# A change to a kernel

A Trainium2 kernel in raw Bass. Each change is traced through the code before it is run; then its result is given, and at the end why.

## The inputs

From the reference program:

~~~python
D_MODEL = 1024
BATCH = 1
SEQ = 256
DEPTH = 2
EPS = 1e-6
NEG_INF = -1e30
FORCE_SCORE = 1e9
HEAD_DIM = 64
ATT_SCALE = HEAD_DIM ** -0.5
NSA_HEADS = 8
NSA_KV_GROUPS = 2
NSA_HPG = NSA_HEADS // NSA_KV_GROUPS
CMP_LEN = 32
CMP_STRIDE = 16
CMP_HIDDEN = 2 * HEAD_DIM
SEL_LEN = 64
SEL_TOPN = 16
WINDOW = 512
NSA_QBLOCK = 64
SB_HEADS = 8
SB_QBLOCK = 128
NSA_Q_W = NSA_HEADS * HEAD_DIM
NSA_KV_W = NSA_KV_GROUPS * HEAD_DIM
NSA_GATE_W = 3 * NSA_HEADS
SB_W = SB_HEADS * HEAD_DIM
ATT_SPLIT_W = [NSA_Q_W] + [NSA_KV_W] * 6 + [NSA_GATE_W] + [SB_W] * 3
ATT_IN_W = sum(ATT_SPLIT_W)
ATT_OUT_W = NSA_Q_W + SB_W
HGRN_EXPAND = 128
HGRN_HEADS = D_MODEL // HGRN_EXPAND
HGRN_DK = HGRN_EXPAND
HGRN_W = HGRN_HEADS * HGRN_DK
HGRN_DV = D_MODEL // HGRN_HEADS
HGRN_CHUNK = 64
REC_IN_W = 2 * HGRN_W + 2 * HGRN_HEADS * HGRN_DV
MOE_GROUPS = 4
MOE_EPG = 8
MOE_EXPERTS = MOE_GROUPS * MOE_EPG
MOE_TOPK = 2
MOE_FF = 256
N_ATT = (DEPTH + 1) // 2
N_REC = DEPTH // 2
~~~

The reference program's inputs, by name, type and shape:

~~~text
x: float32 [1, 256, 1024]
norm_mix: float32 [2, 1024]
norm_ffn: float32 [2, 1024]
att_w_in: float32 [1, 1024, 2840]
att_w_out: float32 [1, 1024, 1024]
cmp_pe_k: float32 [1, 32, 64]
cmp_w1_k: float32 [1, 2048, 128]
cmp_w2_k: float32 [1, 128, 64]
cmp_pe_v: float32 [1, 32, 64]
cmp_w1_v: float32 [1, 2048, 128]
cmp_w2_v: float32 [1, 128, 64]
rec_w_in: float32 [1, 1024, 4096]
rec_lb_logits: float32 [2, 1024]
rec_gnorm: float32 [1, 128]
rec_w_out: float32 [1, 1024, 1024]
moe_w_grp: float32 [2, 1024, 4]
moe_b_grp: float32 [2, 4]
moe_w_exp: float32 [2, 1024, 32]
moe_b_exp: float32 [2, 32]
moe_w_gate: float32 [2, 32, 1024, 256]
moe_w_up: float32 [2, 32, 1024, 256]
moe_w_down: float32 [2, 32, 256, 1024]
final_norm: float32 [1024]
~~~

## The kernel

This version passes the check below. Parts that the changes do not touch are left out, as marked.

~~~python
from contextlib import ExitStack
import concourse.bass as bass
from concourse import mybir
F32 = mybir.dt.float32
F32R = mybir.dt.float32r
I32 = mybir.dt.int32
ALU = mybir.AluOpType
ACT = mybir.ActivationFunctionType
AX = mybir.AxisListType
P = 128
T = 256
TT = T // P
D = 1024
KD = D // P
NL = 2
EPS = 1e-6
NEG = -1e30
DH = 64
NSA_H, NSA_G = 8, 2
HPG = NSA_H // NSA_G
SB_H = 8
CMP_LEN, CMP_STRIDE = 32, 16
NC = (T - CMP_LEN) // CMP_STRIDE + 1
LP = CMP_LEN // 2
GELU_A, GELU_B = 0.7978845608028654, 0.044715
RH, RK, RV, CH = 8, 128, 128, 64
NCH = T // CH
GR, EPG = 4, 8
NE = GR * EPG
FF = 256
KF = FF // P
QE = 4
CAP = P // QE
# ... lines 34 to 39 stand in the diff
assert UNITS_PER_QUAD == NU and SPARE == KD // 2
C_KC, C_VC, C_KS, C_VS, C_KW, C_VW, C_GATE, C_QB = 512, 640, 768, 896, 1024, 1152, 1280, 1304
C_KB, C_VB = C_QB + 512, C_QB + 1024
U_Q, U_KV, U_WG, U_CMP, U_QB, U_KB, U_VB, U_WO = range(8)
ATT_UNITS = 9
REC_UNITS = 10
RING_UNITS_MOE = NQ * NU - SPARE
BASE_REC = ATT_UNITS + RING_UNITS_MOE
BASE_MOE = [ATT_UNITS, BASE_REC + REC_UNITS]
BASE_LOOP = [b + 2 * NU - SPARE for b in BASE_MOE]
def ring_plan():
    n_units = BASE_MOE[1] + RING_UNITS_MOE
    slot, needed, loads = [], [], []
    last_use, count = [-1] * NU, [0] * NU
    for u in range(n_units):
        mixer = u < ATT_UNITS or BASE_REC <= u < BASE_MOE[1]
        if u in BASE_MOE:
            last_use[HI_SLOT] = u - 1
        pick = min((i for i in range(NU) if not (mixer and i == HI_SLOT)),
                   key=lambda i: (last_use[i], i == HI_SLOT, i))
        slot.append(pick)
        needed.append(last_use[pick] + 1)
        count[pick] += 1
        loads.append(count[pick])
        last_use[pick] = u
    for b in BASE_LOOP:
        for u in range(b, b + NU * (NQ - 3)):
            assert slot[u + NU] == slot[u] and needed[u + NU] == needed[u] + NU and loads[u + NU] == loads[u] + 1
        assert slot[b - 1] == slot[b + NU - 1]
    return slot, needed, loads
HI_SLOT = NU - 1
RING_SLOT, RING_NEEDED, RING_LOADS = ring_plan()
ATT_QUARTERS, REC_QUARTERS, MIX_QUARTERS = 4 * 3, 4 * 8, 4 * 2
WG = 280
HIGH_BEFORE = {"q": 0, "kv": 4, "wg": 8, "att": 9, "mix0": 21, "rec": 29, "mix1": 61}
LOW_POOL = {"att": 0, "mix0": 12, "rec": 20, "mix1": 36}
LOW_DVE = {"q": 0, "kv": 4, "wg": 8, "rec": 9}
assert HIGH_BEFORE["mix1"] == 9 + ATT_QUARTERS + MIX_QUARTERS + REC_QUARTERS
class Chain:
    def __init__(self, eng, semaphore, base=0):
        self.eng, self.semaphore, self.base, self.n = eng, semaphore, base, 0
    def __call__(self, ins):
        self.n += 1
        ins.then_inc(self.semaphore, 1)
        self.eng.wait_ge(self.semaphore, self.base + self.n)
class Arena:
    def __init__(self, tensor):
        self.tensor, self.at = tensor, 0
    def __call__(self, *shape):
        n = 1
        for s in shape:
            n *= s
        ap = self.tensor[:, self.at:self.at + n]
        self.at += n
        assert self.at <= self.tensor.shape[1], self.at
        if len(shape) == 2:
            return ap.rearrange("p (a b) -> p a b", a=shape[0])
        if len(shape) == 3:
            return ap.rearrange("p (a b c) -> p a b c", a=shape[0], b=shape[1])
        if len(shape) == 4:
            return ap.rearrange("p (a b c d) -> p a b c d", a=shape[0], b=shape[1], c=shape[2])
        return ap
def spread(ap, axis, n):
    a = ap.unsqueeze(axis)
    shape = list(a.shape)
    shape[axis] = n
    return a.broadcast_to(shape)
def hybrid_trunk(nc, x, norm_mix, norm_ffn, att_w_in, att_w_out, cmp_pe_k, cmp_w1_k, cmp_w2_k, cmp_pe_v,
                 cmp_w1_v, cmp_w2_v, rec_w_in, rec_lb_logits, rec_gnorm, rec_w_out, moe_w_grp, moe_b_grp,
                 moe_w_exp, moe_b_exp, moe_w_gate, moe_w_up, moe_w_down, final_norm, out):
    ctx = ExitStack()
    with ctx:
        address = {}
        def sb(name, shape, dt=F32):
            address[name] = (nc.sbuf_base + 31) // 32 * 32
            return ctx.enter_context(nc.sbuf_tensor(name, shape, dt))
        class Signals(dict):
            def __missing__(self, name):
                self[name] = ctx.enter_context(nc.semaphore(name))
                return self[name]
        s = Signals()
        SB_BANKS = (4, 5, 0, 1)
        ring = sb("ring", [P, NU, UW])
        h = sb("h", [P, TT, D])
        xg = sb("xg", [P, TT, D])
        xT = sb("xT", [P, KD, T])
        xg_parts = xg[:, :, :].rearrange("p t (k j) -> p t k j", k=KD)
        gain = sb("gain", [P, D])
        ident = sb("ident", [P, P])
        ones = sb("ones", [P, P])
        earlier = sb("earlier", [P, P])
        iota_slot = sb("iota_slot", [P, CAP])
        rank = sb("rank", [P, NE])
        iota_i = sb("iota_i", [P, NE], I32)
        norm_sum = sb("norm_sum", [P, 2 * NL + 1, TT])
        norm_part = sb("norm_part", [P, 2, TT, 4])
        norm_rstd = sb("norm_rstd", [P, 2 * NL + 1, TT])
        eps_col = sb("eps_col", [P, 1])
        w_route = sb("w_route", [P, KD, GR + NE])
        b_route = sb("b_route", [P, GR + NE])
        logit = sb("logit", [P, TT, GR + NE])
        route_t = sb("route_t", [P, 4, TT, NE])
        route_s = sb("route_s", [P, 16, TT])
        chosen = sb("chosen", [P, 2, TT, NE])
        member = sb("member", [P, TT, NE])
        slot_of = sb("slot_of", [P, TT, NE])
        share = sb("share", [P, TT, NE])
        weight = sb("weight", [P, 2, TT])
        passes_f = sb("passes_f", [P, PASS_MAX])
        passes = [sb(f"passes{l}", [1, 1], I32) for l in range(NL)]
        lb_rows = sb("lb_rows", [P, P])[:, :]
        gnorm = sb("gnorm", [P, RV])[:, :]
        arena_t = sb("arena", [P, 19600])
        psum = ctx.enter_context(nc.psum_tensor("psum", [P, 8, 512], F32))
        def bank(b):
            return psum[:, b, :]
# ... lines 156 to 161 stand in the diff
        vsw = a(TT, 280)
# ... lines 163 to 168 stand in the diff
        pe_rows = a(2, P)
        causal = a(2, P)
        cmp_bias = a(2)
        cmp_x = a(2, 2 * NC)
        cmp_g = a(2, 2 * NC)
        cmp_h = a(2, 2 * NC)
        hv4 = a(NSA_G, 4, 32)
        vc4 = a(NSA_G, DH)
        assert a.at >= SPARE // 2 * UW
        qbT = a(4, T)
        kbT = a(4, T)
        vb = a(TT, SB_H * DH)
        a.at = ztmp_at = (a.at + 7) // 8 * 8
        ztmp = a(3, 384)
        zt = a(3, 384)
        za = a(2, 384)
        before_query = a(P)
        later_own = a(P)
        att_front = a.at
        a.at = tail
        a.at += 8 * T
        later_all = a(P)
        ident_r_at = a.at
        a.at += P
        before_r_at = a.at
        a.at += P
        kcT = a(NC)
        cmask = a(TT, NC)
        cvis = a(TT, NC)
        cs = a(TT, NSA_H, NC)
        gates = a(TT, 3 * NSA_H)
        cstat = a(4, TT * NSA_H)
        stat = a(2, 4, HPG)
        square = qbT.rearrange("p h t -> p (h t)")
        att_end = a.at
        assert att_front <= tail, (att_front, tail)
        a = Arena(arena_t)
        rA, rD, rQ, r3 = (a(RH, T) for _ in range(4))
        rv = a(TT, D)
        rC, r1, r2 = (a(RH, T) for _ in range(3))
        assert a.at == tail
        rB = a(RH, T)
        reset = gain[:, :]
        last_state = a(RH * RV)
        states = [xT[:, 0:4, :].rearrange("p k t -> p (k t)"), xT[:, 4:8, :].rearrange("p k t -> p (k t)"),
                  last_state]
        decay = a(RH, NCH)
        lb = a(2 * RH)
        lbt = a(4, RH)
        ostat = a(3, TT * RH)
        rec_end = a.at
        koR = rB.rearrange("p h t -> p (h t)").rearrange("p (t d) -> p t d", t=TT)
        aM = rA
        o_rows = r1.rearrange("p h t -> p (h t)").rearrange("p (t d) -> p t d", t=TT)
        e_gate = rC.rearrange("p h t -> p (h t)").rearrange("p (t d) -> p t d", t=TT)
        square_rec = r2.rearrange("p h t -> p (h t)")[:, 0:D]
        def rounded(name, shape, place, at=0):
            return nc.alloc_sbuf_tensor_at(name, shape, F32R, offset=address[place] + at)
        x_hi = rounded("x_hi", [P, KD, T], "xT")
        x_lo = rounded("x_lo", [P, TT, KD, P], "xg")
        w_hi = rounded("w_hi", [P, 2, KD, 256], "ring", 4 * UW * HI_SLOT)
        w_lo = rounded("w_lo", [P, NU, KD, 512], "ring")
        q_lo = rounded("q_lo", [P, 4, KD, P], "arena", 4 * scores_at)
        wg_hi = rounded("wg_hi", [P, KD, WG], "arena", 4 * ztmp_at)
        wg_lo = rounded("wg_lo", [P, KD, WG], "ring", 4 * UW * RING_SLOT[U_WG])
        wg = ring[:, RING_SLOT[U_WG], 0:KD * WG].rearrange("p (k n) -> p k n", k=KD)
        def q_quarter(i):
            return ring[:, RING_SLOT[U_Q], :].rearrange("p (k g n) -> p k g n", k=KD, g=NSA_G)\
                [:, :, :, i * DH:(i + 1) * DH]
        def by_group(ap):
            return ap.rearrange("p k (g d) -> p k g d", g=NSA_G)
        ident_r = rounded("ident_r", [P, P], "arena", 4 * ident_r_at)
        before_r = rounded("before_r", [P, P], "arena", 4 * before_r_at)
        mix_hi = rounded("mix_hi", [P, 8, T], "arena", 4 * tail)
        mix_lo = rounded("mix_lo", [P, 8, T], "xT")
# ... lines 244 to 252 left out
        def split_low(eng, base, r, stage):
            eng.wait_ge(s["w_high"], HIGH_BEFORE[stage] + r + 1)
            on_dve = stage == "kv" or stage == "rec" and r % 2 == 0
# ... lines 256 to 258 left out
        a.at = tail
# ... lines 260 to 266 left out
        a.at = tail + RH * T
# ... lines 268 to 304 left out
        def _(sp):
# ... lines 306 to 322 left out
            assert len(plan) == ATT_UNITS
# ... lines 324 to 328 left out
            assert len(plan_rec) == REC_UNITS
# ... lines 330 to 363 left out
        def _(pool):
# ... lines 365 to 381 left out
            link(pool.memset(ident[:, :], 0.0))
            pool.affine_select(out=ident[:, :], in_=ident[:, :], compare_op=ALU.not_equal, fill=1.0, base=0,
                               pattern=[[-1, P]], channel_multiplier=1).then_inc(s["ident_done"], 1)
            pool.memset(eps_col[:, :], EPS).then_inc(s["eps_done"], 1)
            pool.memset(kv2[:, :, NSA_G, :], 0.0).then_inc(s["kv2_zero"], 1)
# ... lines 387 to 391 left out
            for dst, fill in ((cmask, NEG), (cvis, 0.0)):
                link(pool.affine_select(out=dst[:, :, :], in_=dst[:, :, :], compare_op=ALU.is_ge, fill=fill,
                                        base=1 - CMP_LEN, pattern=[[P, TT], [-CMP_STRIDE, NC]],
# ... lines 395 to 411 left out
            pool.tensor_copy(ident_r[:, :], ident[:, :]).then_inc(s["const_done"], 1)
# ... lines 413 to 424 left out
            def left(hh):
                sl = slice(4 * hh, 4 * hh + 4)
# ... lines 427 to 431 left out
            def k_out(hh):
                sl = slice(4 * hh, 4 * hh + 4)
# ... lines 434 to 436 left out
            def k_in(hh):
                sl = slice(4 * hh, 4 * hh + 4)
# ... lines 439 to 473 left out
        def _(act):
# ... lines 475 to 521 left out
            for i, pe in enumerate((cmp_pe_k, cmp_pe_v)):
                act.dma_start(pe_rows[0:LP, i, :], pe[0].rearrange("(j two) d -> j (two d)", two=2))\
# ... lines 524 to 533 left out
            def proj(n):
                act.wait_ge(s["proj_psum"], n + 1)
                src = bank(n % 2)
                if n == 0:
                    act.activation(qT[:, 0:2, :], src.rearrange("p (a t) -> p a t", a=2), ACT.Copy,
                                   scale=DH ** -0.5).then_inc(s["proj_even"], 1)
                elif n == 2:
                    last = None
                    for kv in range(2):
                        for g in range(NSA_G):
                            part = bank(0)[g * DH:(g + 1) * DH, kv * T:(kv + 1) * T]
                            act.activation(kv2[0:DH, kv, g, :], part, ACT.Copy).then_inc(s["kv2_done"], 1)
                            last = act.activation(kv2[DH:P, kv, g, 0:T - 1], part[:, 1:T], ACT.Copy)
                            if (kv, g) != (1, 1):
                                last.then_inc(s["kv2_done"], 1)
                    last.then_inc(s["proj_even"], 1)
                elif n == 4:
                    act.activation(vsw[:, 0, :], src[:, 0:280], ACT.Copy).then_inc(s["proj_even"], 1)
                elif n == 6:
                    act.activation(qbT[:, 0:2, :], src.rearrange("p (a t) -> p a t", a=2), ACT.Copy,
                                   scale=DH ** -0.5).then_inc(s["proj_even"], 1)
                elif n == 8:
                    act.activation(kbT[:, 0:2, :], src.rearrange("p (a t) -> p a t", a=2), ACT.Copy)\
                        .then_inc(s["proj_even"], 1)
                elif n == 10:
                    act.activation(vb[:, :, 0:256], src.rearrange("p (t n) -> p t n", t=TT), ACT.Copy)\
                        .then_inc(s["proj_even"], 1)
# ... lines 561 to 571 left out
            proj(0)
# ... lines 573 to 576 left out
            proj(2)
            act.wait_ge(s["cmp_inner"], 1)
            act.activation(cmp_g, cmp_g, ACT.Exp, scale=-2.0 * GELU_A).then_inc(s["cmp_exp"], 1)
            proj(4)
            act.wait_ge(s["cmp_kv"], 1)
            act.activation(kcT[0:DH, :], bank(5)[0:DH, 0:NC], ACT.Copy).then_inc(s["cmp_kv_done"], 1)
            act.activation(kcT[DH:P, :], bank(5)[0:DH, NC:2 * NC], ACT.Copy).then_inc(s["cmp_kv_done"], 1)
# ... lines 584 to 603 left out
            for u in range(8):
# ... lines 605 to 607 left out
                if n in (6, 8, 10):
                    proj(n)
# ... lines 610 to 620 left out
                act.activation(probsT[:, u % 2, 0, :], bank(2), ACT.Copy).then_inc(s["nsa_pT_even"], 1)
# ... lines 622 to 631 left out
            for g in range(NSA_G):
# ... lines 633 to 700 left out
            def log_f(hh):
                sl = slice(4 * hh, 4 * hh + 4)
# ... lines 703 to 705 left out
            def decay_exps(hh, first):
                sl = slice(4 * hh, 4 * hh + 4)
# ... lines 708 to 759 left out
            for t in range(TT):
                act.wait_ge(s["o_psum"], t + 1)
                o_ps = psum[:, 4 + 2 * t:6 + 2 * t, :].rearrange("p b n -> p (b n)")
                for hd in range(RH):
                    d = slice(hd * RV, (hd + 1) * RV)
# ... lines 765 to 773 left out
                act.activation(mix_hi[:, 4 * (b % 2):4 * (b % 2) + 4, (b // 2) * P:(b // 2 + 1) * P],
                               bank(b).rearrange("p (k t) -> p k t", k=4), ACT.Copy).then_inc(s["recT_high"], 1)
            mix_and_norm(1, before)
            experts(1)
            for t in range(TT):
                norm(4, t, square_moe)
        @block.vector
        def _(dve):
            link = Chain(dve, s["dve_chain"])
            def norm(v, t):
                dve.wait_ge(s["norm_rstd"], TT * v + t + 1)
                if v == 0:
                    dve.wait_ge(s["gain_first"], 16)
                else:
                    dve.wait_ge(s["gain_loaded"], 16 * v)
                rows, dst, g = h[:, t, :], xg[:, t, :], gain[:, :]
                if v < 2 * NL:
                    rows = rows.rearrange("p (j k) -> p j k", k=KD)
                    dst = xg_parts[:, t].rearrange("p k j -> p j k")
                    g = g.rearrange("p (j k) -> p j k", k=KD)
                dve.scalar_tensor_tensor(out=dst, in0=rows, scalar=norm_rstd[:, v, t:t + 1],
                                         in1=g, op0=ALU.mult, op1=ALU.mult)\
                    .then_inc(s["xg_done"], 1)
            def xT_half(v, t):
                dve.wait_ge(s["xT_psum"], 4 * v + 2 * t + 2)
                dve.tensor_copy((x_hi if v in (0, 2) else xT)[:, 4:8, t * P:(t + 1) * P],
                                bank(2 * t + 1).rearrange("p (k t) -> p k t", k=4)).then_inc(s["xT_back"], 1)
            def x_low(v, t):
                dve.wait_ge(s["xT_front"], TT * v + t + 1)
                dve.wait_ge(s["xT_back"], TT * v + t + 1)
                dve.tensor_tensor(x_lo[:, t], psum[:, 2 * t:2 * t + 2, :].rearrange("p b (k c) -> p (b k) c", k=4),
                                  x_hi[:, :, t * P:(t + 1) * P].bitcast(F32), ALU.subtract)\
                    .then_inc(s["x_lo_done"], 1)
            for t in range(TT):
                norm(0, t)
            xT_half(0, 0)
            x_low(0, 0)
            xT_half(0, 1)
            for i in range(4):
                dve.wait_ge(s["w_high"], i + 1)
                dve.tensor_tensor(by_group(q_lo[:, i]), q_quarter(i), by_group(quarter_hi(i).bitcast(F32)),
                                  ALU.subtract).then_inc(s["w_low_dve"], 1)
                if i == 0:
                    x_low(0, 1)
            for r in (0, 1):
                split_low(dve, U_KV, r, "kv")
            def proj(n):
                dve.wait_ge(s["proj_psum"], n + 1)
                src = bank(n % 2)
                pair = src.rearrange("p (a t) -> p a t", a=2)
                if n in (1, 7):
                    dst = (qT if n == 1 else qbT)[:, 2:4, :]
                    ins = dve.tensor_scalar(dst, pair, DH ** -0.5, None, ALU.mult)
                elif n == 3:
                    ins = dve.tensor_copy(ksw, pair)
                elif n == 5:
                    ins = dve.tensor_copy(vsw[:, 1, :], src[:, 0:280])
                elif n == 9:
                    ins = dve.tensor_copy(kbT[:, 2:4, :], pair)
                else:
                    ins = dve.tensor_copy(vb[:, :, 256:512], src.rearrange("p (t n) -> p t n", t=TT))
                ins.then_inc(s["proj_odd"], 1)
            proj(1)
            dve.wait_ge(s["pe_psum"], 1)
            dve.wait_ge(s["kv2_zero"], 1)
            dve.tensor_copy(kv2[:, :, NSA_G, 0:CMP_LEN:2], bank(5)[:, 0:2 * LP].rearrange("p (a j) -> p a j", a=2))\
                .then_inc(s["pe_done"], 1)
            for r in (2, 3):
                split_low(dve, U_KV, r, "kv")
            dve.wait_ge(s["w_high"], HIGH_BEFORE["wg"] + 1)
            dve.tensor_tensor(wg_lo[:, :, :], wg, wg_hi[:, :, :].bitcast(F32), ALU.subtract)\
# ... lines 845 to 854 stand in the diff
            dve.tensor_tensor(cmp_g, cmp_g, cmp_x, ALU.mult).then_inc(s["cmp_inner"], 1)
            dve.wait_ge(s["cmp_exp"], 1)
            link(dve.tensor_scalar(cmp_g, cmp_g, 1.0, None, ALU.add))
            link(dve.reciprocal(cmp_g, cmp_g))
            dve.wait_ge(s["const_done"], 1)
            dve.tensor_tensor(cmp_h, cmp_x, cmp_g, ALU.mult).then_inc(s["cmp_h_done"], 1)
            dve.wait_ge(s["cmp_h_done"], 1)
            for g in range(NSA_G):
                dve.tensor_copy(hv4[:, g, :, 0:NC], spread(cmp_h[:, 1, g * NC:(g + 1) * NC], 1, 4))\
                    .then_inc(s["cmp_h_done"], 1)
            proj(5)
            dve.wait_ge(s["gate_exp"], 1)
            link(dve.tensor_scalar(gates, gates, 1.0, None, ALU.add))
            link(dve.reciprocal(gates, gates))
            dve.wait_ge(s["cmp_scores"], 1)
            for t in range(TT):
                for g in range(NSA_G):
                    c = t * HPG * NC
                    link(dve.tensor_tensor(cs[:, t, g * HPG:(g + 1) * HPG], bank(4 + g)[:, c:c + HPG * NC]
                                           .rearrange("p (h c) -> p h c", h=HPG),
                                           spread(cmask[:, t, :], 1, HPG), ALU.add))
            flat = cs.rearrange("p t h c -> p (t h) c")
            link(dve.tensor_reduce(cstat[:, 0, :], flat, AX.X, ALU.max))
            dve.tensor_tensor(flat, flat, spread(cstat[:, 0, :], 2, NC), ALU.subtract)\
                .then_inc(s["cmp_shifted"], 1)
            def mask(u):
                t, nk = u // 4, P * (u // 4 + 1)
                dve.wait_ge(s["nsa_scores"], u + 1)
                if u >= 2:
                    dve.wait_ge(s["nsa_pT"], u - 1)
                src = (psum[:, 4:6, :].rearrange("p b n -> p (b n)")[:, 0:HPG * nk]
                       .rearrange("p (i k) -> p i k", i=HPG))
                if t == 0:
                    m = spread(causal[:, 1, :], 1, HPG)
                else:
                    m = spread(causal.rearrange("p a k -> p (a k)"), 1, HPG)
                v = scores[:, u % 2, :, 0:nk]
                dve.tensor_tensor(v, src, m, ALU.add).then_inc(s["nsa_masked"], 1)
                dve.wait_ge(s["nsa_masked"], u + 1)
                dve.tensor_reduce(stat[:, u % 2, 0, :], v, AX.X, ALU.max, negate=True)\
                    .then_inc(s["nsa_max"], 1)
            def scale(u):
                t, br, g, nk = u // 4, u // 2 % 2, u % 2, P * (u // 4 + 1)
                dve.wait_ge(s["nsa_exp"], HPG * (u + 1))
                link(dve.reciprocal(stat[:, u % 2, 2, :], stat[:, u % 2, 1, :]))
                c = (br + 1) * NSA_H + g * HPG
                link(dve.tensor_tensor(stat[:, u % 2, 3, :], stat[:, u % 2, 2, :], gates[:, t, c:c + HPG], ALU.mult))
                v = scores[:, u % 2, :, 0:nk]
                dve.tensor_tensor(v, v, spread(stat[:, u % 2, 3, :], 2, nk), ALU.mult)\
                    .then_inc(s["nsa_scaled"], 1)
            mask(0)
            dve.wait_ge(s["cmp_probs"], 1)
            link(dve.tensor_reduce(cstat[:, 1, :], flat, AX.X, ALU.add))
            link(dve.reciprocal(cstat[:, 2, :], cstat[:, 1, :]))
            link(dve.tensor_tensor(cstat[:, 3, :].rearrange("p (t h) -> p t h", t=TT),
                                   cstat[:, 2, :].rearrange("p (t h) -> p t h", t=TT),
                                   gates[:, :, 0:NSA_H], ALU.mult))
            link(dve.tensor_tensor(flat, flat, spread(cstat[:, 3, :], 2, NC), ALU.mult))
            for t in range(TT):
                dve.tensor_tensor(cp[:, t, :, 0:NC], cs[:, t], spread(cvis[:, t, :], 1, NSA_H), ALU.mult)\
                    .then_inc(s["cmp_p_done"], 1)
            for u in range(8):
                if u + 1 < 8:
                    mask(u + 1)
                scale(u)
                if PROJ_AT.get(u) in (7, 9, 11):
                    proj(PROJ_AT[u])
                if u >= 4:
                    dve.wait_ge(s["nsa_pT"], u + 1)
                    if u >= 6:
                        dve.wait_ge(s["nsa_pv"], u - 1)
                    dve.tensor_copy(probsT[:, u % 2, 1, :], bank(3)).then_inc(s["nsa_pT_odd"], 1)
# ... lines 927 to 948 left out
            def add_mix(l, banks):
                v = 2 * l + 1
                for m in range(4):
                    for t in range(TT):
                        c = slice(m * 256, (m + 1) * 256)
# ... lines 954 to 1085 left out
            def key(m):
# ... lines 1087 to 1090 left out
                dve.tensor_tensor(v, v, spread(lbt[:, 0, 2 * m:2 * m + 2], 2, T), ALU.mult)\
                    .then_inc(s["rec_key"], 1)
            def cumulate(hh):
                sl = slice(4 * hh, 4 * hh + 4)
# ... lines 1095 to 1103 left out
            def queries(hh):
                sl = slice(4 * hh, 4 * hh + 4)
# ... lines 1106 to 1140 left out
            for c in range(NCH - 1):
                dve.wait_ge(s["state_psum"], c + 1)
                kv = psum[:, 2 * (c % 2):2 * (c % 2) + 2, :].rearrange("p b n -> p (b n)")
                if c == 0:
                    dve.tensor_copy(states[0], kv).then_inc(s["state_done"], RH)
                else:
                    for hd in range(RH):
                        d = slice(hd * RV, (hd + 1) * RV)
                        dve.scalar_tensor_tensor(out=states[c][:, d], in0=states[c - 1][:, d],
                                                 scalar=decay[:, hd, c:c + 1], in1=kv[:, d],
# ... lines 1151 to 1153 left out
            for t in range(TT):
                dve.wait_ge(s["o_rstd"], t + 1)
                o_ps = psum[:, 4 + 2 * t:6 + 2 * t, :].rearrange("p b n -> p (b n)")
                for hd in range(RH):
                    d = slice(hd * RV, (hd + 1) * RV)
# ... lines 1159 to 1162 left out
            for b in range(4):
                dve.wait_ge(s["recT_high"], b + 1)
                part = (slice(None), slice(4 * (b % 2), 4 * (b % 2) + 4), slice(b // 2 * P, (b // 2 + 1) * P))
# ... lines 1166 to 1170 left out
        def _(pe):
# ... lines 1172 to 1174 left out
            def transposes(v, t):
                for half in range(2):
                    pe.wait_ge(s["xg_done"], TT * v + t + 1)
                    for k in range(4):
                        last = pe.transpose(bank(2 * t + half)[:, k * P:(k + 1) * P], xg_parts[:, t, 4 * half + k, :],
                                            ident[:, :])
                    last.then_inc(s["xT_psum"], 1)
            def keep_clock(n, b):
                for _ in range(n):
                    pe.matmul(bank(b)[:, 0:P], ident[:, :], ident[:, :], start=True, stop=True)
# ... lines 1185 to 1191 left out
                return r[:, 0:KD * n].rearrange("p (k n) -> p k n", k=KD)
            def tile_T(dst, lhs):
                for k in range(KD):
                    last = pe.matmul(dst, lhs(k), xT[:, k, :], start=(k == 0), stop=(k == KD - 1))
                return last
            def tile_rows(dst, t, rhs):
                for k in range(KD):
                    last = pe.matmul(dst, xT[:, k, t * P:(t + 1) * P], rhs(k), start=(k == 0), stop=(k == KD - 1))
                return last
            def three(dst, ready, a_hi, a_lo, b_hi, b_lo, a_first):
                for k in range(KD):
                    pe.matmul(dst, a_hi(k), b_hi(k), start=(k == 0), stop=False)
                    if a_first:
                        pe.matmul(dst, a_hi(k), b_lo(k), start=False, stop=False)
                    else:
                        pe.matmul(dst, a_lo(k), b_hi(k), start=False, stop=False)
                if ready is not None:
                    pe.wait_ge(*ready)
                for k in range(KD):
                    if a_first:
                        last = pe.matmul(dst, a_lo(k), b_hi(k), start=False, stop=(k == KD - 1))
                    else:
                        last = pe.matmul(dst, a_hi(k), b_lo(k), start=False, stop=(k == KD - 1))
                return last
            def proj(n):
                if n >= 2:
                    pe.wait_ge(s["proj_odd" if n % 2 else "proj_even"], (n - 2) // 2 + 1)
                b = bank(n % 2)
                if n < 4:
                    for i in range(2):
                        r = 2 * (n % 2) + i
                        pe.wait_ge(s["w_low_dve"], LOW_DVE["q" if n < 2 else "kv"] + r + 1)
                        last = three(b[:, i * T:(i + 1) * T], (s["x_lo_done"], TT) if n == 0 and i == 0 else None,
                                     lambda k: quarter_hi(r)[:, k, :],
                                     lambda k: (q_lo[:, r] if n < 2 else quarter_lo(U_KV, r))[:, k, :],
                                     lambda k: x_hi[:, k, :], lambda k: x_lo[:, :, k, :], False)
                elif n in (4, 5):
                    t = n - 4
                    pe.wait_ge(s["w_low_dve"], LOW_DVE["wg"] + 1)
                    last = three(b[:, 0:WG], None, lambda k: x_hi[:, k, t * P:(t + 1) * P],
                                 lambda k: x_lo[:, t, k, :], lambda k: wg_hi[:, k, :], lambda k: wg_lo[:, k, :], True)
                elif n in (6, 7, 8, 9):
                    for i in range(2):
                        r = 2 * (n - 6) + i
                        pe.wait_ge(s["w_low_pool"], LOW_POOL["att"] + r + 1)
                        last = three(b[:, i * T:(i + 1) * T], None,
                                     lambda k: quarter_hi(r)[:, k, :], lambda k: quarter_lo(U_QB, r)[:, k, :],
                                     lambda k: x_hi[:, k, :], lambda k: x_lo[:, :, k, :], False)
                else:
                    pe.wait_ge(s["w_low_pool"], LOW_POOL["att"] + 2 * (n - 6) + 2)
                    high, low = half_parts(U_QB, n - 6)
                    for t in range(TT):
                        last = three(b[:, t * 256:(t + 1) * 256], None, lambda k: x_hi[:, k, t * P:(t + 1) * P],
                                     lambda k: x_lo[:, t, k, :], lambda k: high[:, k, :],
                                     lambda k: low[:, k, :], True)
                last.then_inc(s["proj_psum"], 1)
            def free_units(k):
                pe.drain().then_inc(s["unit_used"], k)
            pe.wait_ge(s["x_lo_done"], 1)
            proj(0)
            proj(1)
            free_units(1)
            pe.wait_ge(s["cmp_small"], 64)
            for i in range(2):
                last = pe.transpose(bank(5)[:, i * LP:(i + 1) * LP], pe_rows[0:LP, i, :], ident[0:LP, 0:LP])
            last.then_inc(s["pe_psum"], 1)
            proj(2)
            proj(3)
            free_units(1)
            w1 = unit(U_CMP).rearrange("p (w j n) -> p w j n", w=2, n=P)
            pe.wait_ge(s["cmp_w1_rest"], 32)
# ... lines 1263 to 1285 stand in the diff
                g, i = divmod(hd, HPG)
                return qT[g * DH:(g + 1) * DH, i, t * P:(t + 1) * P]
            for t in range(TT):
                for hd in range(NSA_H):
                    g = hd // HPG
                    c = (t * HPG + hd % HPG) * NC
                    last = pe.matmul(bank(4 + g)[:, c:c + NC], q_of(hd, t), kcT[g * DH:(g + 1) * DH, :],
                                     start=True, stop=True)
            last.then_inc(s["cmp_scores"], 1)
            def nsa_scores(u):
                t, br, g, nk = u // 4, u // 2 % 2, u % 2, P * (u // 4 + 1)
                if u == 0:
                    pe.wait_ge(s["cmp_shifted"], 1)
                    pe.wait_ge(s["proj_odd"], 2)
                else:
                    pe.wait_ge(s["nsa_masked"], u)
                dst = psum[:, 4:6, :].rearrange("p b n -> p (b n)")
                for i in range(HPG):
                    last = pe.matmul(dst[:, i * nk:(i + 1) * nk], q_of(g * HPG + i, t),
                                     ksw[g * DH:(g + 1) * DH, br, 0:nk], start=True, stop=True)
                last.then_inc(s["nsa_scores"], 1)
            def nsa_T(u):
                pe.wait_ge(s["nsa_scaled"], u + 1)
                if u >= 1:
                    pe.wait_ge(s["nsa_pT_even"], u)
                if u >= 5:
                    pe.wait_ge(s["nsa_pT_odd"], u - 4)
                for kb in range(u // 4 + 1):
                    for i in range(HPG):
                        last = pe.transpose(bank(2 + kb)[:, i * P:(i + 1) * P],
                                            scores[:, u % 2, i, kb * P:(kb + 1) * P], ident[:, :])
                last.then_inc(s["nsa_pT"], 1)
            def nsa_pv(u):
                t, br, g = u // 4, u // 2 % 2, u % 2
                pe.wait_ge(s["nsa_pT_even"], u + 1)
                if u >= 4:
                    pe.wait_ge(s["nsa_pT_odd"], u - 3)
                acc = bank(6 + g).rearrange("p (a t) -> p a t", a=2)
                for kb in range(t + 1):
                    for par in range(2):
                        heads = probsT[:, u % 2, kb, :].rearrange("p (a two q) -> p a two q", two=2, q=P)
                        last = pe.matmul(acc[par * DH:(par + 1) * DH, :, t * P:(t + 1) * P],
                                         vsw[:, kb, br * P + g * DH:br * P + (g + 1) * DH], heads[:, :, par, :],
                                         start=False, stop=True, skip_group_check=True)
                last.then_inc(s["nsa_pv"], 1)
            nsa_scores(0)
            for u in range(8):
                if u + 1 < 8:
                    nsa_scores(u + 1)
                if u == 1:
                    pe.wait_ge(s["cmp_pT_done"], 1)
                    for i in range(HPG):
                        for g in range(NSA_G):
                            last = pe.matmul(bank(6 + g)[i % 2 * DH:(i % 2 + 1) * DH, i // 2 * T:(i // 2 + 1) * T],
                                             vc4[i * 32:(i + 1) * 32, g, :], pcT[i * 32:(i + 1) * 32, g, :],
                                             start=(i < 2), stop=True, skip_group_check=True)
                        if i % 2:
                            last.then_inc(s["cmp_pv"], 1)
                            pe.wait_ge(s["cmp_pv"], i // 2 + 1)
                if u >= 1:
                    nsa_pv(u - 1)
                if u in PROJ_AT:
                    proj(PROJ_AT[u])
                    if PROJ_AT[u] in (7, 9, 11):
                        free_units(1)
                if u == 0:
                    pe.wait_ge(s["cmp_p_done"], 2)
                    for g in range(NSA_G):
                        for t in range(TT):
                            last = pe.transpose(bank(5)[:, g * T + t * P:g * T + (t + 1) * P],
                                                cp[:, t, g * HPG:(g + 1) * HPG, :].rearrange("p h c -> p (h c)"),
                                                ident[:, :])
# ... lines 1358 to 1360 left out
            def sb_z(hd):
# ... lines 1362 to 1369 left out
                pe.matmul(z[:, 0:T], kbT[p0:p0 + DH, j, 0:P], qbT[p0:p0 + DH, j, :], start=True, stop=True,
                          skip_group_check=True)
                pe.matmul(z[:, T:T + P], kbT[p0:p0 + DH, j, P:T], qbT[p0:p0 + DH, j, P:T], start=False, stop=True,
# ... lines 1373 to 1378 left out
            def sb_e(hd):
                pe.wait_ge(s["sb_t"], hd + 1)
                z, t = bank(SB_BANKS[hd % 4]), zt[:, hd % 3, :]
                pe.matmul(z[:, 0:T], later_own, t[:, 0:T], start=False, stop=True, skip_group_check=True)
                pe.matmul(z[:, P:T], later_all, t[:, T:T + P], start=False, stop=True, skip_group_check=True)
                pe.matmul(z[:, T:T + P], later_own, t[:, T:T + P], start=False, stop=True, skip_group_check=True)\
                    .then_inc(s["sb_e"], 1)
            def sb_pv(hd):
# ... lines 1387 to 1391 left out
                acc = bank(2 + j // 2)[p0:p0 + DH, j % 2 * T:(j % 2 + 1) * T]
                w, p = vb[:, :, hd * DH:(hd + 1) * DH], za[:, hd % 2, :]
                pe.matmul(acc, w[:, 0, :], p[:, 0:T], start=(hd % 4 < 2), stop=True, skip_group_check=True)
                pe.matmul(acc[:, P:T], w[:, 1, :], p[:, T:T + P], start=False, stop=True, skip_group_check=True)\
# ... lines 1396 to 1409 left out
            def mix(l, base, banks, tile_ready=None):
                for m in range(4):
# ... lines 1412 to 1421 left out
                    if m % 2:
                        free_units(1)
# ... lines 1424 to 1452 left out
            def quad(l, n, before):
# ... lines 1454 to 1489 left out
                for t in range(TT):
                    pe.transpose(bank(4)[:, FF + t * P:FF + (t + 1) * P],
                                 slots_share[:, t].rearrange("p e c -> p (e c)"), ident[:, :])
                pe.wait_ge(s[f"hid{l}"], 2 * n + 2)
                for j in range(KF):
                    last = pe.transpose(bank(4)[:, j * P:(j + 1) * P], hid[:, j::KF], ident[:, :])
# ... lines 1496 to 1530 left out
            pe.transpose(bank(7)[:, 0:2 * RH], lb_rows[0:2 * RH, :], ident[0:2 * RH, 0:2 * RH])\
# ... lines 1532 to 1534 left out
            for m in range(8):
# ... lines 1536 to 1538 left out
                for i in range(2):
# ... lines 1540 to 1544 left out
                    three(b[:, i * T:(i + 1) * T], (s["x_lo_done"], 2 * TT) if r == 0 else None,
                          lambda k: quarter_hi(r)[:, k, :], lambda k: quarter_lo(BASE_REC, r)[:, k, :],
                          lambda k: x_hi[:, k, :], lambda k: x_lo[:, :, k, :], False).then_inc(s["rec_psum"], 1)
                if m % 2:
                    free_units(1)
            for m in range(8, 16):
# ... lines 1551 to 1561 left out
                if m % 2:
                    free_units(1)
# ... lines 1564 to 1566 left out
            for b in range(4):
                t, half = b // 2, b % 2
                for i in range(4):
                    last = pe.transpose(bank(b)[:, i * P:(i + 1) * P], rD[:, 4 * half + i, t * P:(t + 1) * P],
                                        ident[:, :])
# ... lines 1572 to 1582 left out
            def state(c):
# ... lines 1584 to 1586 left out
                kv = psum[:, 2 * (c % 2):2 * (c % 2) + 2, :].rearrange("p b n -> p (b n)")
                for hd in range(RH):
                    d = slice(hd * P, (hd + 1) * P)
                    last = pe.matmul(kv[:, d], koR[p0:p0 + CH, t, d], rv[p0:p0 + CH, t, d], start=True, stop=True)
# ... lines 1591 to 1597 left out
            for t in range(TT):
                pe.wait_ge(s["rec_a_masked"], 4)
                acc = psum[:, 4 + 2 * t:6 + 2 * t, :].rearrange("p b n -> p (b n)")
                for hd in range(RH):
                    d = slice(hd * P, (hd + 1) * P)
                    pe.matmul(acc[:, d], aMv[:, t * RH + hd, :], rv[:, t, d], start=(hd % 4 == 0), stop=True,
                              skip_group_check=True)
                for c in (2 * t, 2 * t + 1):
# ... lines 1606 to 1608 left out
                    for hd in range(RH):
                        d = slice(hd * P, (hd + 1) * P)
# ... lines 1611 to 1615 left out
            for b in range(4):
                t, half = b // 2, b % 2
                pe.wait_ge(s["o_done"], 4 * b + 4)
                for i in range(4):
                    d = (4 * half + i) * P
                    last = pe.transpose(bank(b)[:, i * P:(i + 1) * P], o_rows[:, t, d:d + P], ident[:, :])
# ... lines 1622 to 1624 left out
        assert max(att_end, rec_end, moe_end) <= arena_t.shape[1], (att_end, rec_end, moe_end)
# ... lines 1626 to 1628 left out
def kernel(**inputs):
# ... lines 1630 to 1638 left out
    args.append(nc.dram_tensor("out", (1, T, D), F32, kind="ExternalOutput").ap())
    hybrid_trunk(nc, *args)
    return run_bass_kernel_spmd(nc, [arrays], core_ids=[0]).results[0]["out"]
~~~

## The check

Each version is built for the chip and then run in the instruction-level simulator with its race detector on. The run must end, and the outputs must be finite and agree with the reference within bounds. A version can fail by a data race, a semaphore race, a deadlock, NaN or inf, wrong values, a read of memory that it has not written, or a refusal by the build. The simulator fills memory that was never written with NaN and refuses most reads of bytes that still belong to an earlier tile.

## Change 1, to the kernel above

~~~diff
--- before.py
+++ after.py
@@ -34,6 +34,7 @@
 NQ = NE // QE
 PASS_MAX = T // CAP
 NU = 6
+WINDOWS = 33
 UW = 4096
 SPARE = 4
 UNITS_PER_QUAD = KD // 2 + KF
@@ -156,6 +157,7 @@
         spare = arena_t[:, 0:SPARE * UW].rearrange("p (s w) -> p s w", s=SPARE)
         tail = SPARE * UW
         a = Arena(arena_t)
+        assert WINDOWS == NSA_G * T // CMP_STRIDE + 1 and T // CMP_STRIDE == NC + 1
         qT = a(4, T)
         kv2 = a(2, NSA_G + 1, T)
         ksw = a(2, T)
@@ -163,6 +165,7 @@
         scores_at = a.at
         scores = a(2, HPG, T)
         probsT = a(2, TT, 512)
+        cmp_rows = probsT[:, 0, 0, 0:P]
         cp = a(TT, NSA_H, 32)
         pcT = a(NSA_G, T)
         w2 = a(2, DH)
@@ -845,10 +848,15 @@
                 .then_inc(s["w_low_dve"], 1)
             proj(3)
             dve.wait_ge(s["cmp_hidden"], 1)
+            for kv in range(2):
+                p = slice(64 * kv, 64 * kv + WINDOWS)
+                dve.tensor_copy(cmp_rows[p, :], bank(5)[p, 256:384]).then_inc(s["cmp_rows_done"], 1)
+            dve.wait_ge(s["cmp_turned"], 1)
             hidden = bank(4)[:, 0:P].rearrange("p (a n) -> p a n", a=2)
-            link(dve.tensor_copy(cmp_bias, hidden[:, :, NSA_G * NC]))
+            link(dve.tensor_copy(cmp_bias, hidden[:, :, WINDOWS - 1]))
             for kv in range(2):
-                link(dve.tensor_scalar(cmp_x[:, kv, :], hidden[:, kv, 0:NSA_G * NC],
+                link(dve.tensor_scalar(cmp_x[:, kv, :].rearrange("p (g c) -> p g c", g=NSA_G),
+                                       hidden[:, kv, 0:WINDOWS - 1].rearrange("p (g c) -> p g c", g=NSA_G)[:, :, 0:NC],
                                        cmp_bias[:, kv:kv + 1], None, ALU.add))
             link(dve.tensor_tensor(cmp_g, cmp_x, cmp_x, ALU.mult))
             link(dve.tensor_scalar(cmp_g, cmp_g, GELU_B, 1.0, ALU.mult, ALU.add))
@@ -1263,23 +1271,23 @@
             pe.wait_ge(s["kv2_done"], 7)
             pe.wait_ge(s["proj_even"], 2)
             pe.wait_ge(s["pe_done"], 1)
-            for kv in range(2):
-                for j in range(LP):
-                    last = pe.matmul(bank(4)[:, 64 * kv:64 * kv + (NSA_G + 1) * NC]
-                                     .rearrange("p (g c) -> p g c", g=NSA_G + 1),
-                                     w1[:, kv, j, :],
-                                     kv2[:, kv, :, 2 * j:2 * j + CMP_STRIDE * (NC - 1) + 1:CMP_STRIDE],
-                                     start=(j == 0), stop=(j == LP - 1))
+            for j in range(LP):
+                for kv in range(2):
+                    last = pe.matmul(bank(5)[64 * kv:64 * kv + WINDOWS, 256:384],
+                                     kv2[:, kv].rearrange("p g t -> p (g t)")[:, 2 * j:2 * j + NSA_G * T + 1:CMP_STRIDE],
+                                     w1[:, kv, j, :], start=(j == 0), stop=(j == LP - 1))
             last.then_inc(s["cmp_hidden"], 1)
             proj(4)
+            pe.wait_ge(s["cmp_rows_done"], 2)
+            pe.transpose(bank(4)[:, 0:P], cmp_rows, ident[:, :]).then_inc(s["cmp_turned"], 1)
+            proj(5)
+            free_units(2)
             pe.wait_ge(s["cmp_h_done"], 3)
             pe.matmul(bank(5)[0:DH, 0:2 * NC], w2[:, 0, :], cmp_h[:, 0, :], start=True, stop=True)
             for g in range(NSA_G):
                 last = pe.matmul(bank(5)[:, 64 + g * DH:64 + (g + 1) * DH],
                                  hv4[:, g, :, :].rearrange("p a c -> p (a c)"), w2[:, 1, :], start=True, stop=True)
             last.then_inc(s["cmp_kv"], 1)
-            proj(5)
-            free_units(2)
             pe.wait_ge(s["cmp_kv_done"], 3)
             pe.wait_ge(s["proj_odd"], 1)
             def q_of(hd, t):
~~~

### Trace

1. Hunks in order.
 - `WINDOWS = 33` is new.
 - An assert ties it to `NSA_G`, `T`, `CMP_STRIDE` and `NC`.
 - `cmp_rows` is a new view of `probsT[:, 0, 0, 0:P]`.
 - DVE: two copies go from `bank(5)` columns 256:384 to `cmp_rows`, incrementing `cmp_rows_done`. A wait on `cmp_turned` follows, then re-indexed reads of `bank(4)`.
 - PE: the compression matmuls swap operands and write `bank(5)` at partitions 0:33 and 64:97, with the loops over j and kv interchanged. A transpose into `bank(4)` is added. `proj(5)` and `free_units(2)` move ahead of the `cmp_h_done` wait.

2. Assert: 2*256/16+1 = 33; `NC` = (256-32)//16+1 = 15 and 256/16 = 16 = `NC`+1. Both halves hold.

3. Does the strided stationary slice stay inside its row? `kv2[:, kv]` flattens to 3*256 = 768 elements. For j=0 the slice is 0:513:16, indices 0 to 512, which is 33. For j=7 it is 14 to 526, for j=15 it is 30 to 542. All stay below 768. The output has 33 partitions by 128 columns and `w1[:, kv, j, :]` supplies 128 columns, so the shapes agree.

4. Are all those elements written? Window w = 16g+c starts at 256g+16c. The upper partitions receive only columns 0:T-1 of groups 0 and 1, so column 255 is unwritten there, but every index is even and the last one touched is 254. Windows 15 and 31 cross into the next group; window 31 reads 512 to 526, and window 32 reads 512 to 542. Pool zeroes all of `kv2[:, :, NSA_G, :]`, and DVE, after `kv2_zero`, writes the even columns 0 to 30 before `pe_done`. PE waits `kv2_done` 7, `proj_even` 2 and `pe_done` 1. Seven plain increments plus the eighth copy's `proj_even` cover all eight ACT copies. Every element is present.

5. Do the two interleaved accumulation groups destroy each other? kv=0 writes partitions 0 to 32, quadrants 0 and 1; kv=1 writes 64 to 96, quadrants 2 and 3. The Trainium skill's PSUM page says a first matmul clears bits over its bank and the quadrants it writes, and that groups in different quadrants of one bank are independent. At j=0 kv=1 clears partitions 64 to 127 only, and kv=0 keeps its sum at j=1. Output partition starts 0 and 64 are legal column tiles. The sums survive to j=15.

6. The old content of `bank(5)` is the positional transposes in columns 0:32. DVE reads them before `pe_done`, on which PE waits before the first matmul. No unordered pair exists there.

7. DVE copies: `dve.wait_ge(s["cmp_hidden"], 1)` precedes both, and the increment sits on the last matmul. Matmuls complete in program order, so kv=0's group is complete too. During the copies PE runs `proj(4)` in `bank(0)`, then waits `cmp_rows_done` 2. No engine is on `bank(5)` beside DVE.

8. `cmp_rows` gets partitions 0:33 and 64:97, yet the transpose reads all 128. Are partitions 33:64 and 97:128 NaN? The skill's TensorE page gives the transpose as `in.T @ identity`. `q_lo` sits at `4 * scores_at`, 4*8*128 = 4096 floats. `scores` takes 2*4*256 = 2048, and `probsT` starts at float 2048, which is exactly `q_lo[:, 2, 0, :]`. DVE writes it with i=2 of the `q_lo` loop on all 128 partitions, and PE has waited `w_low_dve` to 9 by `proj(4)`. The leftover rows are therefore finite low parts.

9. Those leftover bytes were written under the name `q_lo` and are read under `arena`. Both are fixed placements that stay allocated, with no pool tile released between them. Whether a simulator would object to the alias is not shown by the lines; this is residual risk. In value, the leftovers become columns 33:64 and 97:128 of `bank(4)`, which DVE never reads.

10. Overwriting `q_lo[2]`: its readers are `proj(1)` matmuls (r=2). DVE passed `proj_psum` 2 in its own `proj(1)` and then `cmp_hidden`, so those reads are over. The next printed writer of this part of `probsT` is ACT for u=0, `probsT[:, u % 2, 0, :]`. Its wait is in a left-out line; its source, `bank(2)`, is produced by PE after the new transpose.

11. Turned data: `bank(4)[n, 64*kv + w]` holds hidden unit n of window w. `hidden[:, :, WINDOWS - 1]` is column 32, the bias window. The destination splits 30 as 2x15; the source splits 32 as 2x16 and takes 0:15. So g=1, c=0 is column 16, matching position 256. The `NC`-packed layout of `cmp_x` is unchanged for `cmp_h` and `hv4`.

12. `bank(4)` ordering: DVE waits `cmp_turned`, incremented on the transpose itself. The next PE write to `bank(4)` is the compressed scores, after `cmp_h_done` 3 and therefore after DVE's reads. The `cmp_kv` matmuls write `bank(5)` after the same wait, past the copies. Both banks are guarded.

13. Is there a cycle? PE `proj(4)` needs `proj_even` 2, supplied by ACT `proj(2)`. PE then needs `cmp_rows_done` 2, which needs `cmp_hidden`, already issued. DVE needs `cmp_turned`, issued before `proj(5)`. `proj(5)` needs `proj_odd` 2 from DVE `proj(3)`, which precedes the `cmp_hidden` wait. ACT needs `cmp_inner` before its `proj(4)`, and nothing upstream of `cmp_inner` needs `proj_even` 3. DVE `proj(5)` follows the `hv4` copies and PE has already produced its bank. No loop forms.

14. Does the early `free_units(2)` release live bytes? It is a drain after `proj(5)`, so PE reads of `w1`, `wg_hi` and `wg_lo` are finished. The DVE subtraction of `wg` ended before `w_low_dve` 9. The later `w2` matmuls read the arena, not the ring. The cumulative value of `unit_used` is the same.

15. Legality: the DVE copies take one fp32 PSUM input, with starts 0 and 64 on both sides. The transpose takes SBUF fp32 and writes fp32 PSUM. `p` becomes a local in the DVE function; any other use lies in left-out lines.

16. Weighing: no ordering or index fault is found. The riskiest new access is the full-height transpose of `cmp_rows`, closed for values by `q_lo = rounded("q_lo", [P, 4, KD, P], "arena", 4 * scores_at)`, which fills the unused rows. Second is the interleaved groups, closed by separate quadrants. The forecast is a pass, with some doubt left on the aliased read and on the group check.

Verdict before the run: it passes the check (chance of passing: 80 in 100).

### Result

The version passed the check. It also gave the right result on a Trainium2 chip.

## Why change 1 passed

A near version failed with a data race:

~~~text
PsumBankConflict: PSUM bank conflict (core 0): PE WRITE(psum) and the earlier PE WRITE(psum) both use PSUM bank 4, partitions 0-31, and nothing orders them: the earlier instruction is PE instruction #283 and engine PE is only synchronized with PE instructions through #258. PSUM collision: two Tensor Engine matmuls from different row tiles (stationary operands at SBUF partitions 0 and 64, tiling mode 64x128) write the same PSUM bank quadrant (partitions 0-127 and 0-127) without ordering. The PE array runs different row tiles of one tiling mode concurrently; on trn2 this is NRT error 1004 (PSUM_COLLISION) at 4 or more fp32 columns per matmul and silently wrong sums at 1-2 columns.
[cut]
~~~

From that version to this one:

~~~diff
--- before.py
+++ after.py
@@ -1280,8 +1280,5 @@
             proj(4)
             pe.wait_ge(s["cmp_rows_done"], 2)
-            for kv in range(2):
-                p = slice(64 * kv, 64 * kv + WINDOWS)
-                last = pe.transpose(bank(4)[:, p], cmp_rows[p, :], ident[p, p])
-            last.then_inc(s["cmp_turned"], 1)
+            pe.transpose(bank(4)[:, 0:P], cmp_rows, ident[:, :]).then_inc(s["cmp_turned"], 1)
             proj(5)
             free_units(2)
~~~

The place most easily broken is the turn from `cmp_rows` back to `bank(4)`. The version uses one instruction, `pe.transpose(bank(4)[:, 0:P], cmp_rows, ident[:, :])`, which reads all 128 partitions, so one full-height operand fills the array and no second row tile exists.

The near version issued two transposes, on `cmp_rows[p, :]` with `p` starting at 0 and at 64, back to back into `bank(4)`. The message names exactly that: stationary operands at SBUF partitions 0 and 64, tiling mode 64x128, both writing bank 4 with nothing ordering them. Their different columns did not help. The deciding rule stands in the message and in the Trainium skill's PSUM page: different row tiles may not write one bank and quadrant at the same time.

The swapped compression matmuls also write one bank twice. Both operands span all 128 partitions, and their outputs lie at 0:33 and 64:97, so they are different column tiles in different quadrants, which that page allows.

The full-height read takes in rows 33:64 and 97:128, which the copies never write. `q_lo[:, 2, 0, :]` left finite values there. They become columns 33:64 and 97:128 of `bank(4)`, and DVE reads only columns 0:33 and 64:97.

The trace in hindsight. The forecast was right. Steps 5 and 11 decided it: separate quadrants for the two accumulations, and the re-indexed windows. The trace never asked how many row tiles the transpose uses, which is what the near version's failure turns on, so its reasons cover that risk only by luck of the single instruction. The pass settles the doubt in step 9 for the simulator's check of unwritten bytes, and the one in step 16 on the group check. The chip run gave the right result. Step 10 rested partly on a left-out wait of ACT.

To carry over. When a PE transpose or matmul is split or merged by partition range, check whether operands at different start partitions write one PSUM bank and quadrant with nothing ordering them; disjoint columns do not make that safe. When a matmul is merged to full height, check that the extra rows hold finite values written in the tile that is read and that they add nothing to the sums; when a transpose is, check that nothing reads the columns that the extra rows become.
